# A change to a kernel

A Trainium2 kernel in raw Bass. Each change is traced through the code before it is run; then its result is given, and at the end why.

## The inputs

From the reference program:

~~~python
D_MODEL = 1024
BATCH = 1
SEQ = 256
DEPTH = 2
N_A = DEPTH // 2
N_B = DEPTH - N_A
CONV_W = 3
HEAD_DIM = 64
N_HEADS = D_MODEL // HEAD_DIM
N_KV_HEADS = 4
GROUP = N_HEADS // N_KV_HEADS
WINDOW = 128
BLOCK = 128
ROT_DIM = HEAD_DIM // 4
ROPE_THETA = 500000.0
D_FF = ((8 * D_MODEL // 3 + 255) // 256) * 256
EPS = 1e-6
NEG = -1e30
DEPTH_2 = 1
MLA_HEADS = 8
Q_LORA_RANK = 256
KV_LORA_RANK = 128
QK_NOPE_DIM = 64
QK_ROPE_DIM = 32
V_HEAD_DIM = 64
MLA_SCALE = (QK_NOPE_DIM + QK_ROPE_DIM) ** -0.5
Q_BLOCK = 128
RET_HEADS = 8
RET_HEAD_DIM = 64
RET_CHUNK = 128
D_MIX = MLA_HEADS * V_HEAD_DIM + RET_HEADS * RET_HEAD_DIM
D_FF_2 = 2816
ROPE_THETA_2 = 10000.0
IN_SIZES = (Q_LORA_RANK, KV_LORA_RANK, QK_ROPE_DIM,
            RET_HEADS * RET_HEAD_DIM, RET_HEADS * RET_HEAD_DIM,
            RET_HEADS * RET_HEAD_DIM, RET_HEADS * RET_HEAD_DIM)
D_IN = sum(IN_SIZES)
SPLIT_POINTS = tuple(int(s) for s in np.cumsum(IN_SIZES)[:-1])
_drawn_inputs = setup_inputs
def setup_inputs(seed=0):
    out = dict(first_inputs(seed))
    for name, value in second_inputs(seed + 1).items():
        if name != "x":
            out[name + "_2"] = value
    return out
def setup_inputs(seed=0):
    import zlib
    import numpy as np
    out = dict(_drawn_inputs(seed))
    spreads = {}
    factors = {'b_sinks': 4.022,
     'ffn1_norm_2': 8.0,
     'mix_norm_2': 7.213,
     'q_norm_2': 8.0,
     'kv_norm_2': 8.0,
     'ffn2_norm_2': 23.341}
    for name, (base, spread) in spreads.items():
        noise = np.random.default_rng([zlib.crc32(name.encode()), seed]).standard_normal(out[name].shape)
        drawn = base * np.exp(spread * noise) if base else spread * noise
        out[name] = __import__('jax').numpy.asarray(drawn.astype(out[name].dtype))
    for name, factor in factors.items():
        out[name] = (out[name] * factor).astype(out[name].dtype)
    return out
~~~

## The kernel

This version passes the check below. Parts that the changes do not touch are left out, as marked.

~~~python
import math
from contextlib import ExitStack
import numpy as np
import concourse.bass as bass
from concourse import mybir
F32 = mybir.dt.float32
F32R = mybir.dt.float32r
BF16 = mybir.dt.bfloat16
I32 = mybir.dt.int32
ALU = mybir.AluOpType
ACT = mybir.ActivationFunctionType
AX = mybir.AxisListType
P = 128
D = 1024
KT = D // P
# ... lines 16 to 30 left out
class Phase:
    def __init__(self, mixer, index, first_chunk, first_block):
        self.mixer, self.index = mixer, index
        self.nb, self.cols, self.kd = (8, 384, 1) if mixer else (11, 512, 2)
# ... lines 35 to 54 left out
B_INDEX, C_INDEX, LAST = 2, 5, 7
# ... lines 56 to 83 left out
def walk_prep(step, t, phase):
    step("turn", t, phase)
    step("parts", t, phase)
# ... lines 87 to 89 left out
def walk_block_step(ph, s, shift, step, freed):
# ... lines 91 to 110 left out
    if s == 1:
        step("parts", 1, ph.index)
# ... lines 113 to 140 left out
def walk_last_follower(ph, step, freed):
    b = ph.nb - 1
    g = ph.g_chunk(b)
    early = 0 if ph.mixer else 2
    step("R", g, early, 0)
    step("G", 1, b, 0)
    step("turn", 0, ph.index + 1)
    step("D", 1, b - 1, 0)
    step("parts", 0, ph.index + 1)
    freed += [*range(g + early, g + ph.cg), *range(ph.d_chunk(b - 1), ph.d_chunk(b - 1) + ph.kd)]
    step("T", 1, b, 0)
    if ph.mixer:
        step("Y", 1, b, 0)
    refill(step, freed, 2 if ph.mixer else 3)
def last_product(ph, step, freed):
    step("D", 1, ph.nb - 1, 0)
    step("tail", 1, ph.index)
    freed += range(ph.d_chunk(ph.nb - 1), ph.d_chunk(ph.nb - 1) + ph.kd)
def walk_mixer(ph, step, freed):
# ... lines 160 to 162 left out
    step("tail", 0, ph.index)
    step("join", 0, ph.index)
    walk_last_follower(ph, step, freed)
def walk_ffn_step(ph, s, shift, step, freed, open_end=None):
    step("G", 0, s, shift)
    if s == 0:
        if open_end:
# ... lines 170 to 172 left out
            step("join", 1, ph.index - 1)
            refill(step, freed, 2)
        else:
            walk_prep(step, 1, ph.index)
# ... lines 177 to 179 left out
    if s == 1 and open_end:
        walk_prep(step, 1, ph.index)
# ... lines 182 to 200 left out
def walk_ffn(eng, ph, step, trips, freed, open_end=None):
# ... lines 202 to 204 left out
    with eng.Fori(0, trips) as turn:
# ... lines 206 to 210 left out
    if ph is FFN4:
# ... lines 212 to 216 left out
        step("finish",)
        return
    step("D", 0, last, 0)
    step("tail", 0, ph.index)
    step("join", 0, ph.index)
    step("T", 1, last - 1, 0)
    walk_last_follower(ph, step, freed)
def walk_attention(step, freed, open_end):
# ... lines 225 to 237 left out
    step("second", 0)
    projects(0, 0, range(1, 4))
    step("join", 1, FFN1.index)
    project(1, 0, 0)
    walk_prep(step, 1, B_INDEX)
    refill(step, freed)
    projects(1, 0, range(1, 4))
    step("second", 1)
    step("rope", 0, 0)
# ... lines 247 to 254 left out
    step("S", 0)
    refill(step, freed, 1)
    step("E", 0)
    step("rope", 1, 0)
# ... lines 259 to 263 left out
    step("rope", 0, 1)
# ... lines 265 to 267 left out
    step("S", 1)
# ... lines 269 to 277 left out
    step("S", 2)
# ... lines 279 to 285 left out
    step("rope", 1, 1)
    step("PT", 2, 0)
    step("PT", 2, 1)
    step("S", 3)
# ... lines 290 to 301 left out
    step("S", 4)
# ... lines 303 to 305 left out
    for kt in range(3, 6):
# ... lines 307 to 311 left out
    step("S", 5)
    step("E", 5)
    step("PV", 4)
    for kt in range(6, 8):
# ... lines 316 to 321 left out
    step("tail", 0, B_INDEX)
# ... lines 323 to 327 left out
    step("join", 0, B_INDEX)
    output(1, 4)
    refill(step, freed, 1)
    walk_prep(step, 0, B_INDEX + 1)
    for kt in range(5, 7):
        output(1, kt)
    refill(step, freed, 4)
def walk_latent(step, freed, open_end):
# ... lines 336 to 350 left out
    step("join", 1, FFN3.index)
    refill(step, freed, 1)
    projects(0, 0, range(1, 4))
    walk_prep(step, 1, C_INDEX)
    refill(step, freed)
    projects(1, 0)
    step("LAT", 0)
# ... lines 358 to 364 left out
    step("LAT", 1)
# ... lines 366 to 387 left out
    for v in range(1, 8):
# ... lines 389 to 394 left out
        if v in (2, 6):
            step("VC", v // 4)
        if v == 4:
            step("RROPE", 1, 1)
        if v in (2, 4, 6):
            step("decay", v // 2 - 1)
# ... lines 401 to 410 left out
    for hd in range(3, 6):
        step("decay", hd)
# ... lines 413 to 417 left out
    step("decay", 6)
# ... lines 419 to 421 left out
    step("decay", 7)
# ... lines 423 to 439 left out
    step("GNvar", 0)
# ... lines 441 to 446 left out
    step("GNvar", 1)
# ... lines 448 to 460 left out
    for kt in range(4, 8):
        output(0, kt)
    step("tail", 0, C_INDEX)
    step("join", 0, C_INDEX)
    for kt in range(4, 6):
        output(1, kt)
    refill(step, freed, 1)
    walk_prep(step, 0, C_INDEX + 1)
    for kt in range(6, 8):
        output(1, kt)
    step("tail", 1, C_INDEX)
    step("join", 1, C_INDEX)
    refill(step, freed, 2)
def walk(eng, step):
# ... lines 475 to 478 left out
    step("parts", 0, 0)
# ... lines 480 to 493 left out
    def end_of_attention():
        step("O", 1, KT - 1)
        freed.append(B_WO + KT - 1)
        step("tail", 1, B_INDEX)
    walk_ffn(eng, FFN1, lambda *a: step(*a, ph=FFN1), 4, freed, lambda: end_of(MIX))
    walk_attention(lambda *a: step(*a, ph=None), freed, lambda: end_of(FFN1))
    walk_ffn(eng, FFN2, lambda *a: step(*a, ph=FFN2), 4, freed, end_of_attention)
    walk_ffn(eng, FFN3, lambda *a: step(*a, ph=FFN3), 4, freed, lambda: end_of(FFN2))
    walk_latent(lambda *a: step(*a, ph=None), freed, lambda: end_of(FFN3))
    walk_ffn(eng, FFN4, lambda *a: step(*a, ph=FFN4), 3, freed)
def two_pi_parts():
    parts, rest = [], 2 * math.pi
    for _ in range(5):
        unit = 2.0 ** (math.floor(math.log2(rest)) - 6)
        parts.append(math.floor(rest / unit) * unit)
        rest -= parts[-1]
    return parts
def build(nc, x_in, stream, consts_in, table_in, pos_in, posts_in, out):
    with ExitStack() as ctx:
        def sem(name):
            return ctx.enter_context(nc.semaphore(name))
        def rows2(name):
            return [sem(f"{name}{t}") for t in range(2)]
# ... lines 517 to 528 left out
        xTh = [place(f"xTh{t}", [P, KT, P], F32R) for t in range(2)]
        xTl = [place(f"xTl{t}", [P, KT, P], F32R) for t in range(2)]
# ... lines 531 to 552 left out
        hg = [place(f"hg{t}", [P, D], F32) for t in range(2)]
# ... lines 554 to 566 left out
        x2h = [place(f"x2h{t}", [P, KT, P], F32R) for t in range(2)]
        x2l = [place(f"x2l{t}", [P, KT, P], F32R) for t in range(2)]
# ... lines 569 to 624 left out
        cos2 = cosT.rearrange("p (t f) -> p t f", t=2)
        sin2 = sinT.rearrange("p (t f) -> p t f", t=2)
        lg_r2, lg_ax, lg_e, lg_s, lg_z, lg_p, lg = (decay_t[:, i, :] for i in range(7))
        pD = [ctx.enter_context(nc.psum_tensor(f"pD{t}", [P, D], F32)) for t in range(2)]
        pG = [ctx.enter_context(nc.psum_tensor(f"pG{t}", [P, 512], F32)) for t in range(2)]
        pT = [ctx.enter_context(nc.psum_tensor(f"pT{t}", [P, 512], F32)) for t in range(2)]
        w_loaded = [sem(f"w_loaded{i}") for i in range(RAW)]
        early_loaded = [sem(f"early_loaded{i}") for i in range(EARLY)]
        w_high_done = sem("w_high_done")
        w_split = sem("w_split")
        w_freed = sem("w_freed")
        first_loaded = [sem(f"first_loaded{i}") for i in range(FIRST)]
        first_done1, warm_ready = sem("first_done1"), sem("warm_ready")
        x0_loaded, x1_loaded = sem("x0_loaded"), sem("x1_loaded")
        ident_loaded, tables_loaded = sem("ident_loaded"), sem("tables_loaded")
        post_loaded = sem("post_loaded")
        out_by_act, out_by_dve, out_stored = sem("out_by_act"), sem("out_by_dve"), sem("out_stored")
# ... lines 642 to 648 stand in the diff
        cuT_ready, conv_done, ah_ready, aT_ready = (rows2(n) for n in ("cuT_ready", "conv_done", "ah_ready", "aT_ready"))
        halo_zero = sem("halo_zero")
        aB_ready, aF_moved = rows2("aB_ready"), rows2("aF_moved")
        q_done0 = sem("q_done0")
        qkv_ready, rope_done, qkT_psum = rows2("qkv_ready"), sem("rope_done"), rows2("qkT_psum")
        kqT_act, kqT_dve = rows2("kqT_act"), rows2("kqT_dve")
        s_done, sm_ready, p_ready, pn_ready = sem("s_done"), sem("sm_ready"), sem("p_ready"), sem("pn_ready")
        sink_set = sem("sink_set")
        pT_psum, pT_ready, pv_done = sem("pT_psum"), sem("pT_ready"), sem("pv_done")
        aoh_ready, aoT_ready = (rows2(n) for n in ("aoh_ready", "aoT_ready"))
        x_done0, u_done0 = sem("x_done0"), sem("u_done0")
        x_out, lat_ss, lr_ready = rows2("x_out"), sem("lat_ss"), sem("lr_ready")
        latT_psum, latf_ready, lath_ready, latT_ready = (sem(n) for n in ("latT_psum", "latf_ready", "lath_ready", "latT_ready"))
        u_out, mqk_ready, mT_psum = rows2("u_out"), rows2("mqk_ready"), sem("mT_psum")
        mqT_ready, mkT_ready = rows2("mqT_ready"), rows2("mkT_ready")
        ms_psum, mmax_ready, mp_ready = sem("ms_psum"), sem("mmax_ready"), sem("mp_ready")
        mpT_psum, mpT_ready, mpv_done = sem("mpT_psum"), sem("mpT_ready"), sem("mpv_done")
        mn_ready, vm_ready, vc_ready = sem("mn_ready"), sem("vm_ready"), sem("vc_ready")
        rrope_done = rows2("rrope_done")
        rT_psum, rqT_ready, rkT_ready = sem("rT_psum"), sem("rqT_ready"), sem("rkT_ready")
        dm_exp, dm_ready = sem("dm_exp"), sem("dm_ready")
        rs_psum, sd_ready, rpv_done = sem("rs_psum"), sem("sd_ready"), sem("rpv_done")
        rgate, silu_ready = sem("rgate"), sem("silu_ready")
        gn_var, gn_r, gs_ready = sem("gn_var"), sem("gn_r"), sem("gs_ready")
        sq_ready, var_psum, ros_ready, yo_ready = sem("sq_ready"), sem("var_psum"), sem("ros_ready"), sem("yo_ready")
        catT_psum, cath_ready, catT_ready = (rows2(n) for n in ("catT_psum", "cath_ready", "catT_ready"))
        trig_ready, sincos_ready = sem("trig_ready"), sem("sincos_ready")
        pool_chain, ve_chain = sem("pool_chain"), sem("ve_chain")
        ax_ready, e_ready, lg_ready = sem("ax_ready"), sem("e_ready"), sem("lg_ready")
        def slot(c):
            return c % RING * CHUNK
        def raw_of(c):
            if RAW <= c < RAW + EARLY:
                return early[:, (c - RAW) * CHUNK:(c - RAW + 1) * CHUNK]
# ... lines 683 to 690 stand in the diff
            return b == (ph.nb - 1 if t else 0)
        def network(ph):
            return (FFN1, FFN2, FFN3, FFN4).index(ph)
        def turned_act(ph, t, b):
            if turned_by_pe(ph, t, b):
                return pT[t][:, 0:256].rearrange("p (k a r) -> p k a r", k=2, a=4)
            return aF[t][:].rearrange("p (a k r) -> p k a r", a=4, k=2)
        def moved_block(ph, t, b, shift):
            return network(ph) * (ph.nb - 1) + b + t + shift * (RING // (ph.cg + ph.kd))
        def branch_done(eng, t, k, half):
            if half == 0:
                eng.wait_ge(d_half[t], k + 1)
            elif t == 0:
                eng.wait_ge(d_done0, k + 1)
            else:
                eng.wait_ge(w_freed, [FFN1.first_chunk, B_FIRST, FFN2.first_chunk, FFN3.first_chunk,
                                      C_FIRST, FFN4.first_chunk, N_CHUNKS][k])
# ... lines 708 to 715 left out
        def proj_done(eng, j, t):
            if t == 0:
                eng.wait_ge(q_done0, j + 1)
            else:
                eng.wait_ge(w_freed, B_FIRST + 4 * (j + 1))
        def x_product(eng, i, t):
            if t == 0:
                eng.wait_ge(x_done0, i + 1)
            else:
                eng.wait_ge(w_freed, C_X[i] + 4)
        block = ctx.enter_context(nc.Block())
        @block.sync
        def _(sp):
# ... lines 729 to 758 left out
            def finish(ph):
                for ready, count, t, half in ((out_by_act, 1, 0, 0), (out_by_act, 2, 0, 1), (out_by_dve, 1, 1, 1)):
                    sp.wait_ge(ready, count)
                    sp.dma_start(out_half(t, half), hg[t][:, 512 * half:512 * half + 512]).then_inc(out_stored, 16)
                sp.wait_ge(out_stored, 64)
            steps = dict(start=start, fill=fill, R=refill, V=V, finish=finish)
            walk(sp, lambda name, *a, ph=None: steps[name](*a, ph) if name in steps else None)
        @block.gpsimd
        def _(pool):
# ... lines 768 to 783 left out
            def tables():
# ... lines 785 to 789 left out
                for unit in (4096.0, 1.0):
                    link(pool.tensor_scalar(kang, ang, 1.0 / (unit * 2 * math.pi), magic, ALU.mult, ALU.add))
                    link(pool.tensor_scalar(kang, kang, magic, None, ALU.subtract))
# ... lines 793 to 798 left out
                link(pool.tensor_scalar(cang, cang, 3.1415925, -3.1415925, ALU.min, ALU.max))
                pool.tensor_scalar(ang, ang, 3.1415925, -3.1415925, ALU.min, ALU.max).then_inc(trig_ready, 1)
                dec = table[:, T_DECAY:T_DECAY + 16]
                link(pool.tensor_scalar(lg_r2, dec, -1.0, 0.0, ALU.mult, ALU.max))
                link(pool.tensor_scalar(lg_ax, dec, 0.0, None, ALU.max))
                pool.tensor_tensor(lg_ax, lg_ax, lg_r2, ALU.add).then_inc(ax_ready, 1)
            def log_decays():
                pool.wait_ge(e_ready, 1)
                link(pool.tensor_scalar(lg_s, lg_e, 2.0, None, ALU.add))
                link(pool.tensor_tensor(lg_s, lg_s, one_neg, ALU.pow))
                link(pool.tensor_tensor(lg_s, lg_s, lg_e, ALU.mult))
                link(pool.tensor_tensor(lg_z, lg_s, lg_s, ALU.mult))
                link(pool.tensor_scalar(lg_p, lg_z, 1.0 / 17, 1.0 / 15, ALU.mult, ALU.add))
                for n in (13, 11, 9, 7, 5, 3, 1):
                    link(pool.tensor_tensor(lg_p, lg_p, lg_z, ALU.mult))
                    link(pool.tensor_scalar(lg_p, lg_p, 1.0 / n, None, ALU.add))
                link(pool.tensor_tensor(lg_p, lg_p, lg_s, ALU.mult))
# ... lines 816 to 825 stand in the diff
                if t == 1 and p == B_INDEX + 1:
                    log_decays()
            def tail(t, k, ph):
                if k < POST_NORMS:
                    pool.wait_ge(pss_ready[t], 2 * (k + 1))
                    link(pool.tensor_scalar(pms[t], pss[t][:, 0:1], pss[t][:, 1:2], EPS, ALU.add, ALU.add))
                    pool.tensor_tensor(prr[t], pms[t], half_neg[:, 0:1], ALU.pow).then_inc(pr_ready[t], 1)
                    if t == 1:
                        pool.wait_ge(h_ready[0], 2 * (k + 1))
                        pool.wait_ge(h_ready[1], 2 * (k + 1))
                        pool.dma_start(post[:], posts_in[k + 1].partition_broadcast(P)).then_inc(post_loaded, 16)
            def rope(t, part, ph):
                if t == 0 and part == 0:
                    return
                pool.wait_ge(qkv_ready[t], 2 + part)
                n = 8 if part else 12
                qk = qkv[t][:, (1024 if part else 256):(1536 if part else 1024)].rearrange("p (a f) -> p a f", f=HD)
# ... lines 843 to 850 left out
                pool.tensor_tensor(a, tmp[0], tmp[1], ALU.subtract).then_inc(rope_done, 1)
                pool.tensor_tensor(b, tmp[2], tmp[3], ALU.add).then_inc(rope_done, 1)
            def S(n, ph):
# ... lines 854 to 861 left out
            def LAT(t, ph):
# ... lines 863 to 866 left out
            def VC(t, ph):
                pool.wait_ge(vm_ready, t + 1)
                z = rv[t][:].rearrange("p (a f) -> p a f", f=HD)
                pool.tensor_tensor(z, z, gn[t][:, 0, :].unsqueeze(2).broadcast_to([P, RET_HEADS, HD]), ALU.subtract).then_inc(vc_ready, 1)
            def decay(hd, ph):
                pool.wait_ge(dm_exp, 3 * (hd + 1))
                pool.tensor_tensor(dm[hd][:, P:2 * P], dm[hd][:, P:2 * P], dtmp[hd % 2][:], ALU.mult).then_inc(dm_ready, 1)
            def GNvar(part, ph):
                g = gn[part]
                pool.wait_ge(gn_var, part + 1)
                pool.tensor_tensor(g[:, 3, :], g[:, 2, :], half_neg, ALU.pow).then_inc(gn_r, 1)
            def finish(ph):
                def weighted(t, cols):
                    return pool.tensor_tensor(hg[t][:, cols], h[t][:, cols], post[:, cols], ALU.mult)
                pool.wait_ge(post_loaded, 16 * (POST_NORMS + 1))
                pool.wait_ge(end_m, 1)
                pool.tensor_tensor(rr[0], ms[0], half_neg[:, 0:1], ALU.pow).then_inc(end_r, 1)
                pool.wait_ge(h_ready[1], 2 * FFN4.index + 1)
# ... lines 885 to 891 stand in the diff
                    steps[name](*args, ph)
            walk(NoLoop(), lambda name, *a, ph=None: None if name in in_loop else step(name, *a, ph=ph))
        @block.scalar
        def _(sc):
            def split_high(c, static, shift):
                if RAW <= static < RAW + EARLY:
                    sc.wait_ge(early_loaded[static - RAW], 16)
                else:
                    loads = static // RAW + 1 - (EARLY // RAW if static >= RAW else 0)
                    sc.wait_ge(w_loaded[static % RAW], 16 * loads + shift * (16 * RING // RAW))
                if static >= RING:
                    sc.wait_ge(w_freed, c - RING + 1)
                sc.activation(w_high[:, slot(static):slot(static) + CHUNK], raw_of(static), ACT.Copy).then_inc(w_high_done, 1)
            def refill(first, n, shift, ph):
                for c in range(first + RING, first + RING + n):
                    if c < N_CHUNKS:
                        split_high(c + shift * RING, c, shift)
# ... lines 909 to 914 left out
                for c in range(first, first + n):
                    split_high(c, c, 0)
            def square(t, p, half):
                if p == 0:
                    sc.wait_ge(x1_loaded if t else x0_loaded, 16)
                else:
                    sc.wait_ge(h_ready[t], 2 * (p - 1) + half + 1)
                cols = slice(512 * half, 512 * half + 512)
                sc.activation(junk[t][:, cols], h[t][:, cols], ACT.Square, scale=D ** -0.5,
                              accum_out=ss[t][:, half:half + 1]).then_inc(ss_ready[t], 1)
            def high_parts(t, high, n):
                for half in range(2):
                    sc.wait_ge(hg_ready[t], n + half + 1)
                    sc.activation(high[t][:, 4 * half:4 * half + 4, :].rearrange("p k r -> p (k r)"),
                                  hg[t][:, 512 * half:512 * half + 512], ACT.Copy).then_inc(xh_ready[t], 1)
            def turn(t, p, ph):
                square(t, p, 0)
# ... lines 932 to 942 stand in the diff
                left, right, third, fourth = slice(0, 512), slice(512, 1024), slice(512, 768), slice(768, 1024)
                square(0, LAST, 0)
                square(0, LAST, 1)
                square(1, LAST, 0)
                sc.wait_ge(h_ready[1], 2 * (LAST - 1) + 2)
                sc.activation(junk[1][:, third], h[1][:, third], ACT.Square, scale=D ** -0.5,
                              accum_out=ss[1][:, 1:2]).then_inc(ss_ready[1], 1)
                sc.wait_ge(h_ready[1], 2 * (LAST - 1) + 3)
                sc.activation(junk[1][:, fourth], h[1][:, fourth], ACT.Square, scale=D ** -0.5,
                              accum_out=ss_end).then_inc(ss_ready[1], 1)
                sc.wait_ge(end_r, 1)
                scaled(0, left).then_inc(out_by_act, 1)
                scaled(0, right).then_inc(out_by_act, 1)
                sc.wait_ge(end_w, 1)
                sc.wait_ge(end_r, 2)
                scaled(1, left).then_inc(out_by_act, 1)
                sc.wait_ge(out_by_act, 3)
                sc.dma_start(out_half(1, 0), hg[1][:, left]).then_inc(out_stored, 16)
            def tail(t, k, ph):
# ... lines 962 to 967 left out
            def G(t, b, shift, ph):
# ... lines 969 to 971 left out
                elif ph.mixer and b == 0:
# ... lines 973 to 975 left out
                if b == 0:
                    sc.wait_ge(r_ready[t], ph.index + 1)
                sc.activation(gate[t][:], pG[t][:, 0:256], ACT.Copy if ph.mixer else ACT.Silu,
                              scale=rr[t]).then_inc(gate_ready[t], 1)
            def T(t, b, shift, ph):
                if ph.mixer:
# ... lines 982 to 1008 left out
            def proj(j, t, c, ph):
                if c == 3:
                    proj_done(sc, j, t)
                    if j == 0:
                        sc.wait_ge(r_ready[t], B_INDEX + 1)
# ... lines 1014 to 1040 left out
            def AT(t, a, ph):
                sc.wait_ge(pv_done, 3 * a + (3 if t else 1))
                sc.activation(xTh[t][:, 4 * a:4 * a + 4, :].rearrange("p k r -> p (k r)"),
                              pv_bank(t, a), ACT.Copy).then_inc(aoh_ready[t], 1)
            def X(i, t, c, ph):
                if c == 3 and i < 4:
                    x_product(sc, i, t)
                    if i == 0:
                        sc.wait_ge(r_ready[t], C_INDEX + 1)
                    dst = [lat[t][:], rqk[t][:, 0:512], rqk[t][:, 512:1024], rv[t][:]][i]
                    sc.activation(dst, pD[t][:, 0:LATENT if i == 0 else 512], ACT.Copy, scale=rr[t]).then_inc(x_out[t], 1)
            def LAT(t, ph):
# ... lines 1053 to 1098 left out
            def decay(hd, ph):
# ... lines 1100 to 1118 left out
            def MAT(t, ph):
                x_product(sc, 4, t)
                sc.wait_ge(mpv_done, 4 * (t + 1))
                sc.activation(xTh[t][:, 0:4, :].rearrange("p k r -> p (k r)"), pD[t][:, 512:1024], ACT.Copy).then_inc(cath_ready[t], 1)
# ... lines 1123 to 1128 left out
            def RY(t, ph):
                sc.wait_ge(yo_ready, t + 1)
                sc.activation(xTh[t][:, 4:8, :].rearrange("p k r -> p (k r)"), yo[t][:], ACT.Copy).then_inc(cath_ready[t], 1)
            steps = dict(start=start, exp_table=exp_table, fill=fill, R=refill, turn=turn, parts=parts, second=second, finish=finish,
                         tail=tail, G=G, T=T, Y=Y, proj=proj, QKT=QKT, E=E, PT=PT, AT=AT, X=X, LAT=LAT, U=U, MT=MT, ME=ME, MPT=MPT, RT=RT, decay=decay, gate=gate_r, silu=silu, MAT=MAT, SQ=SQ, RY=RY)
            walk(sc, lambda name, *a, ph=None: steps[name](*a, ph) if name in steps else None)
        @block.vector
        def _(ve):
# ... lines 1137 to 1142 left out
            def split_low(c, static):
                ve.wait_ge(w_high_done, c + 1)
                ve.tensor_tensor(w_low[:, slot(static):slot(static) + CHUNK], raw_of(static),
                                 w_high[:, slot(static):slot(static) + CHUNK].bitcast(F32), ALU.subtract).then_inc(w_split, 1)
            def refill(first, n, shift, ph):
                for c in range(first + RING, first + RING + n):
                    if c < N_CHUNKS:
                        split_low(c + shift * RING, c)
            def start(ph):
                ve.memset(warm[:], 0.0).then_inc(warm_ready, 1)
                ve.wait_ge(ident_loaded, 16)
            def sinks():
                ve.wait_ge(tables_loaded, 48)
                chain(ve.tensor_scalar(nsink[:], table[:, T_SINK:T_SINK + 16], -1.0, None, ALU.mult))
            def fill(first, n, ph):
                for c in range(first, first + n):
                    split_low(c, c)
            def gained(t, col, n):
                for half in range(2):
                    ve.wait_ge(hT_psum[t], n + half + 1)
                    g = feats[:, col + 4 * half:col + 4 * half + 4].unsqueeze(2).broadcast_to([P, 4, P])
# ... lines 1164 to 1186 stand in the diff
                def added(t, cols, branch):
                    return ve.scalar_tensor_tensor(h[t][:, cols], branch, 0.5, h[t][:, cols],
                                                   ALU.mult, ALU.add).then_inc(h_ready[t], 1)
                def weighted(t, cols):
                    return ve.tensor_tensor(hg[t][:, cols], h[t][:, cols], post[:, cols], ALU.mult)
                ve.wait_ge(post_loaded, 16 * (POST_NORMS + 1))
                for half, cols in enumerate((left, right)):
                    branch_done(ve, 0, k, half)
                    added(0, cols, pD[0][:, cols])
                    ve.wait_ge(h_ready[0], 2 * k + half + 1)
                    chain(weighted(0, cols))
                joined()
                branch_done(ve, 1, k, 0)
                added(1, left, pD[1][:, left])
                ve.wait_ge(ss_ready[0], 2 * (LAST + 1))
                ve.tensor_scalar(ms[0], ss[0][:, 0:1], ss[0][:, 1:2], EPS, ALU.add, ALU.add).then_inc(end_m, 1)
                ve.wait_ge(d_quarter, 1)
# ... lines 1204 to 1213 left out
                ve.scalar_tensor_tensor(hg[1][:, right], h[1][:, right], rr[1], post[:, right],
                                        ALU.mult, ALU.mult).then_inc(out_by_dve, 1)
            def tail(t, k, ph):
                if k < POST_NORMS:
                    ve.wait_ge(post_loaded, 16 * (k + 1))
                    for half in range(2):
                        cols = slice(512 * half, 512 * half + 512)
                        ve.wait_ge(pss_ready[t], 2 * k + half + 1)
                        chain(ve.tensor_tensor(hg[t][:, cols], pD[t][:, cols], post[:, cols], ALU.mult))
            def join(t, k, ph):
# ... lines 1224 to 1226 left out
                for half in range(2):
# ... lines 1228 to 1230 left out
                    branch, factor = (hg, prr[t]) if k < POST_NORMS else (pD, 1.0 if k == C_INDEX else 0.5)
                    ve.scalar_tensor_tensor(h[t][:, cols], branch[t][:, cols], factor, h[t][:, cols],
                                            ALU.mult, ALU.add).then_inc(h_ready[t], 1)
            def G(t, b, shift, ph):
                n = ph.first_block + b + 1 + shift * (RING // (ph.cg + ph.kd))
                ve.wait_ge(gate_ready[t], n)
                if ph.mixer:
# ... lines 1238 to 1248 left out
            def T(t, b, shift, ph):
                n = ph.first_block + b + 1 + shift * (RING // (ph.cg + ph.kd))
                if ph.mixer:
# ... lines 1252 to 1261 left out
                else:
                    ve.wait_ge(ah_ready[t], n)
                    ve.tensor_tensor(aTl[t][:].rearrange("p k (a r) -> p k a r", a=4), turned_act(ph, t, b),
                                     aTh[t][:].rearrange("p k (a r) -> p k a r", a=4).bitcast(F32), ALU.subtract).then_inc(aT_ready[t], 1)
            def Y(t, b, shift, ph):
                ve.wait_ge(ah_ready[t], ph.first_block + b + 1)
                ve.tensor_tensor(aTl[t][:, 0, :], yT[t][:], aTh[t][:, 0, :].bitcast(F32), ALU.subtract).then_inc(aT_ready[t], 1)
            def rope(t, part, ph):
# ... lines 1270 to 1278 left out
                ve.tensor_tensor(a, rtmp[0][:], rtmp[1][:], ALU.subtract).then_inc(rope_done, 1)
# ... lines 1280 to 1284 left out
            def S(n, ph):
# ... lines 1286 to 1306 left out
            def AT(t, a, ph):
                ve.wait_ge(aoh_ready[t], a + 1)
                ve.tensor_tensor(xTl[t][:, 4 * a:4 * a + 4, :].rearrange("p k r -> p (k r)"), pv_bank(t, a),
                                 xTh[t][:, 4 * a:4 * a + 4, :].rearrange("p k r -> p (k r)").bitcast(F32),
                                 ALU.subtract).then_inc(aoT_ready[t], 1)
            def LAT(t, ph):
# ... lines 1313 to 1316 left out
                ve.tensor_tensor(latTl[:], latf[:], latTh[:].bitcast(F32), ALU.subtract).then_inc(latT_ready, 1)
# ... lines 1318 to 1341 left out
            def sums(x1, x2, tmp):
                joined()
                chain(ve.tensor_tensor(x1, tmp[0], tmp[1], ALU.subtract))
# ... lines 1345 to 1377 left out
            def VC(t, ph):
# ... lines 1379 to 1398 left out
            def GNvar(part, ph):
# ... lines 1400 to 1412 left out
            def MAT(t, ph):
                ve.wait_ge(cath_ready[t], 1)
                ve.tensor_tensor(xTl[t][:, 0:4, :].rearrange("p k r -> p (k r)"), pD[t][:, 512:1024],
                                 xTh[t][:, 0:4, :].rearrange("p k r -> p (k r)").bitcast(F32), ALU.subtract).then_inc(catT_ready[t], 1)
            def RL(t, ph):
                ve.wait_ge(cath_ready[t], 2)
                ve.tensor_tensor(xTl[t][:, 4:8, :].rearrange("p k r -> p (k r)"), yo[t][:],
                                 xTh[t][:, 4:8, :].rearrange("p k r -> p (k r)").bitcast(F32), ALU.subtract).then_inc(catT_ready[t], 1)
            steps = dict(start=start, fill=fill, R=refill, turn=turn, parts=parts, second=second, finish=finish, tail=tail, join=join, G=G, V=V, T=T, Y=Y,
                         rope=rope, QKT=QKT, S=S, N=N, AT=AT, LAT=LAT, U=U, RROPE=RROPE, RSUM=RSUM, MT=MT, MS=MS, MN=MN, VC=VC, RT=RT, RM=RM, GNvar=GNvar, GNout=GNout,
                         MAT=MAT, RY=RY, RL=RL)
            walk(ve, lambda name, *a, ph=None: steps[name](*a, ph) if name in steps else None)
        @block.tensor
        def _(pe):
# ... lines 1427 to 1438 left out
            def first(t, kt0, kt1, ph):
                for kt in range(kt0, kt1):
                    if kt % 4 == 0:
                        pe.wait_ge(hg_ready[t], kt // 4 + 1)
# ... lines 1443 to 1445 left out
                    mm = pe.matmul(pG[t][:, 0:MIX.cols], hg[t][:, kt * P:(kt + 1) * P],
                                   first_w[:, kt * MIX.cols:(kt + 1) * MIX.cols], start=kt == 0, stop=kt == KT - 1)
                if kt1 == KT:
                    mm.then_inc(first_done1 if t else g_done0, 1)
            def turn(t, p, ph):
                for kt in range(KT):
                    if kt % 4 == 0:
                        if p == 0:
                            pe.wait_ge(x1_loaded if t else x0_loaded, 16)
                        else:
                            pe.wait_ge(h_ready[t], 2 * (p - 1) + kt // 4 + 1)
                    mm = turned((pG, pT)[kt // 4][t][:, kt % 4 * P:(kt % 4 + 1) * P], h[t][:, kt * P:(kt + 1) * P])
                    if kt % 4 == 3:
                        mm.then_inc(hT_psum[t], 1)
            def G(t, b, shift, ph):
                if ph.mixer and b == 0:
                    return
                c0 = ph.g_chunk(b)
                have = 0
# ... lines 1465 to 1472 stand in the diff
                    mm = three_passes(pG[t][:, 0:ph.cols], xTh[t][:, kt, :], xTl[t][:, kt, :], slot(c0 + kt * ph.cols // CHUNK) + kt * ph.cols % CHUNK, ph.cols,
                                      kt == 0, kt == KT - 1)
                    have = need
                    if t == 1 and (kt + 1) * ph.cols // CHUNK > kt * ph.cols // CHUNK:
                        mm.then_inc(w_freed, 1)
                    if t == 0 and kt == KT - 1:
                        mm.then_inc(g_done0, 1)
            def T(t, b, shift, ph):
                if not ph.mixer and not turned_by_pe(ph, t, b):
                    return
                pe.wait_ge(act_ready[t], ph.first_block + b + 1)
                if ph.mixer:
                    turned(pT[t][:, 0:P], gate[t][:, 0:P])
                    turned(pT[t][:, P:2 * P], act[t][:, 0:P]).then_inc(actT_psum[t], 1)
                else:
                    turned(pT[t][:, 0:P], act[t][:, 0:P])
                    turned(pT[t][:, P:2 * P], act[t][:, P:2 * P]).then_inc(actT_psum[t], 1)
# ... lines 1490 to 1501 left out
                    mm = three_passes(pD[t][:, 512 * half:512 * half + 512], aTh[t][:, k, :], aTl[t][:, k, :],
                                      slot(c) + 512 * half, 512, b == 0 and k == 0, last and k == ph.kd - 1)
                    if t == 1 and half == 1:
                        mm.then_inc(w_freed, 1)
                    elif last and k == ph.kd - 1:
                        mm.then_inc(d_done0 if half else d_half[t], 1)
                for quarter in (2, 3) if ends else ():
                    dst = pT[0][:, 0:256] if quarter == 3 else pD[1][:, 512:768]
                    for k in range(ph.kd):
                        mm = three_passes(dst, aTh[t][:, k, :], aTl[t][:, k, :], slot(ph.d_chunk(b) + k) + 256 * quarter, 256,
                                          quarter == 3 and k == 0, k == ph.kd - 1)
                        if quarter == 3:
                            mm.then_inc(w_freed, 1)
                        elif k == ph.kd - 1:
                            mm.then_inc(d_quarter, 1)
            def proj(j, t, c, ph):
# ... lines 1518 to 1526 stand in the diff
                for i in range(2):
                    kt = 2 * c + i
                    mm = three_passes(dst, high[t][:, kt, :], low[t][:, kt, :], slot(w) + 512 * i, 512, kt == 0, kt == KT - 1)
                if t == 1:
                    mm.then_inc(w_freed, 1)
                elif c == 3:
                    mm.then_inc(q_done0, 1)
            def QKT(t, part, ph):
                pe.wait_ge(rope_done, 2 * (2 * part + t + 1))
                if part == 0:
                    for i in range(2):
                        mm = turned(pD[t][:, P * i:P * (i + 1)], qkv[t][:, 256 + P * i:256 + P * (i + 1)])
                    mm.then_inc(qkT_psum[t], 1)
                for i in range(4):
                    first = 512 + 512 * part + P * i
                    mm = turned((pG[t][:] if part else pD[t][:, 512:1024])[:, i * P:(i + 1) * P], qkv[t][:, first:first + P])
                mm.then_inc(qkT_psum[t], 1)
# ... lines 1544 to 1550 stand in the diff
                if n in (3, 4):
                    pe.wait_ge(kqT_dve[t], 2)
                if n >= 1:
                    pe.wait_ge(sm_ready, 2 * n)
                for x in range(count):
                    for p in range(2):
                        part = slice(HD * p, HD * p + HD)
                        mm = pe.matmul(pT[p][:, P * keys * x:P * keys * (x + 1)], qT[t][part, 4 * a + first + x, :],
                                       kT[part, a, 0:P * keys], start=True, stop=True)
                mm.then_inc(s_done, 1)
            def PT(n, p, ph):
                count, keys = heads_of(n)[3:]
                pe.wait_ge(pn_ready, 2 * n + p + 1)
                if n in (2, 3) and p == 0:
                    pe.wait_ge(aoT_ready[n - 2], 1)
                for kt in range(keys):
                    for x in range(count):
# ... lines 1568 to 1582 left out
            def out_product(t, kt, w):
                for half in range(2):
                    mm = three_passes(pD[t][:, 512 * half:512 * half + 512], xTh[t][:, kt, :], xTl[t][:, kt, :],
                                      slot(w) + 512 * half, 512, kt == 0, kt == KT - 1)
                    if kt == KT - 1 and half == 0:
                        mm.then_inc(d_half[t], 1)
                if t == 1:
                    mm.then_inc(w_freed, 1)
                elif kt == KT - 1:
                    mm.then_inc(d_done0, 1)
            def O(t, kt, ph):
                if kt % 4 == 0:
                    pe.wait_ge(aoT_ready[t], kt // 4 + 1)
                if kt == 0 and t == 1:
                    turned_copied(SETS - 2)
                if t == 0:
                    pe.wait_ge(w_split, B_WO + kt + 1)
                out_product(t, kt, B_WO + kt)
# ... lines 1601 to 1607 stand in the diff
                if t == 0:
                    pe.wait_ge(w_split, w + 1)
                for k in range(2):
                    kt = 2 * c + k
                    mm = three_passes(pD[t][:, 0:n], xTh[t][:, kt, :], xTl[t][:, kt, :], slot(w) + 512 * k, n, kt == 0, kt == KT - 1)
                if t == 1:
                    mm.then_inc(w_freed, 1)
                elif c == 3:
                    mm.then_inc(x_done0, 1)
            def LAT_(t, ph):
                pe.wait_ge(x_out[t], 1)
                for k in range(3):
                    mm = turned(pD[t][:, 512 + P * k:512 + P * (k + 1)], lat[t][:, P * k:P * (k + 1)])
                mm.then_inc(latT_psum, 1)
            def U(t, ph):
                pe.wait_ge(latT_ready, t + 1)
                if t == 1:
# ... lines 1625 to 1631 stand in the diff
                        pe.wait_ge(w_split, w + 1)
                    for half in range(2):
                        if k < 2:
                            mm = three_passes((pG, pT)[half][0][:, 0:384], latTh[:, k, :], latTl[:, k, :], slot(w) + 384 * half, 384,
                                              k == 0, k == 1)
                        else:
                            mm = three_passes((pG, pT)[half][1][:], latTh[:, k, :], latTl[:, k, :], slot(w) + 512 * half, 512, True, True)
                    if t == 1:
                        mm.then_inc(w_freed, 1)
                if t == 0:
                    mm.then_inc(u_done0, 1)
            def MT(t, ph):
                pe.wait_ge(mqk_ready[t], 2)
                for i, src in enumerate((mq, mk)):
                    for hd in range(MLA_HEADS):
                        mm = turned((pG, pT)[hd // 4][i][0:QK, hd % 4 * P:(hd % 4 + 1) * P], src[:, hd, :])
                    mm.then_inc(mT_psum, 1)
# ... lines 1649 to 1738 left out
            steps = dict(start=start, turn=turn, first=first, G=G, D=Dn, T=T, proj=proj, QKT=QKT, S=S, PT=PT, PV=PV, O=O, X=X, LAT=LAT_,
                         U=U, MT=MT, MS=MS, MPT=MPT, MPV=MPV, RT=RT, RS=RS, RPV=RPV, VAR=VAR, GT=GT, Oc=Oc)
            walk(pe, lambda name, *a, ph=None: steps[name](*a, ph) if name in steps else None)
# ... lines 1742 to 1744 left out
def weight_chunks(w):
    parts = []
# ... lines 1747 to 1751 left out
    def blocks(ph, inputs, output):
        found = {}
        wide = ph.cols // len(inputs)
        for b in range(ph.nb):
# ... lines 1756 to 1758 left out
            for k in range(ph.kd):
                q = np.arange(P)
                rows = P * b + q if ph.mixer else 2 * P * b + 64 * (q % 4) + 32 * k + q // 4
                found[ph.d_chunk(b) + k] = output[rows]
        parts.extend(found[c] for c in sorted(found))
# ... lines 1764 to 1771 left out
    parts.extend(sliced(np.concatenate([kv[:, 256:], kv[:, :256]], axis=1)))
    order = [head_at(i, p) for i in range(PAIRS) for p in range(2)]
    q = w["b_w_q"][0].reshape(D, HEADS, HD)[:, order, :].reshape(D, D)
    for j in range(2):
        parts.extend(sliced(q[:, 512 * j:512 * j + 512]))
    parts.extend(w["b_w_o"][0].reshape(HEADS, HD, D)[order].reshape(KT, P, D))
# ... lines 1778 to 1780 left out
    parts.extend(sliced(w_in[:, 0:LATENT], 512 - LATENT))
    uq, ukv = w["w_uq_2"][0], w["w_ukv_2"][0].reshape(KV_RANK, MLA_HEADS, 2, HD)
    pad = np.zeros((P, CHUNK - uq.shape[1]), uq.dtype)
    for i in range(4):
        if i == 2:
            parts.extend(np.concatenate([uq[P * k:P * (k + 1)], pad], axis=1) for k in range(2))
            parts.append(ukv.transpose(0, 2, 1, 3).reshape(P, CHUNK))
        parts.extend(sliced(w_in[:, LATENT + 512 * i:LATENT + 512 * (i + 1)]))
    parts.extend(w["w_o_2"][0].reshape(KT, P, D))
    blocks(FFN4, [w["ffn2_w_gate_2"][0], w["ffn2_w_up_2"][0]], w["ffn2_w_down_2"][0])
    return np.ascontiguousarray(np.stack(parts))
# ... lines 1792 to 1836 left out
~~~

## The check

Each version is built for the chip and then run in the instruction-level simulator with its race detector on. The run must end, and the outputs must be finite and agree with the reference within bounds. A version can fail by a data race, a semaphore race, a deadlock, NaN or inf, wrong values, a read of memory that it has not written, or a refusal by the build. The simulator fills memory that was never written with NaN and refuses most reads of bytes that still belong to an earlier tile.

## Change 1, to the kernel above

~~~diff
--- before.py
+++ after.py
@@ -642,7 +642,7 @@
         d_quarter, end_m, end_r, end_w = sem("d_quarter"), sem("end_m"), sem("end_r"), sem("end_w")
         h_ready, ss_ready, r_ready = (rows2(n) for n in ("h_ready", "ss_ready", "r_ready"))
         pss_ready, pr_ready = (rows2(n) for n in ("pss_ready", "pr_ready"))
-        hT_psum, hg_ready, xh_ready, xT_ready = (rows2(n) for n in ("hT_psum", "hg_ready", "xh_ready", "xT_ready"))
+        hT_psum, hg_ready, xh_ready, xT_left, xT_right = (rows2(n) for n in ("hT_psum", "hg_ready", "xh_ready", "xT_left", "xT_right"))
         g_done0, d_done0 = sem("g_done0"), sem("d_done0")
         d_half = rows2("d_half")
         gate_ready, act_ready, actT_psum = (rows2(n) for n in ("gate_ready", "act_ready", "actT_psum"))
@@ -683,8 +683,11 @@
             return raw[:, c % RAW * CHUNK:(c % RAW + 1) * CHUNK]
         def out_half(t, half):
             return out[P * t:P * (t + 1), 512 * half:512 * half + 512]
-        def xT_base(p):
-            return 2 * p + (2 if p > B_INDEX else 0)
+        def x_number(p, second=0):
+            return p + second + (1 if p > B_INDEX else 0)
+        def x_made(eng, t, number, halves=(0, 1)):
+            for half in halves:
+                eng.wait_ge((xT_left, xT_right)[half][t], number + 1)
         def freed_by(ph, b, out_part):
             return ph.d_chunk(b) + ph.kd if out_part else ph.g_chunk(b) + ph.cg
         def turned_by_pe(ph, t, b):
@@ -816,10 +819,21 @@
                 link(pool.tensor_scalar(lg_p, lg_p, 2.0, None, ALU.mult))
                 link(pool.tensor_tensor(lg_p, lg_p, lg_r2, ALU.add))
                 pool.tensor_scalar(lg, lg_p, -1.0, None, ALU.mult).then_inc(lg_ready, 1)
+            def low_right(t, high, low, number):
+                pool.wait_ge(xh_ready[t], 2 * number + 2)
+                pool.tensor_tensor(low[t][:, 4:8, :].rearrange("p k r -> p (k r)"), hg[t][:, 512:1024],
+                                   high[t][:, 4:8, :].rearrange("p k r -> p (k r)").bitcast(F32),
+                                   ALU.subtract).then_inc(xT_right[t], 1)
+            def second(t, ph):
+                low_right(t, x2h, x2l, x_number(B_INDEX, 1))
             def parts(t, p, ph):
+                if p > 0:
+                    low_right(t, xTh, xTl, x_number(p))
                 pool.wait_ge(ss_ready[t], 2 * (p + 1))
                 link(pool.tensor_scalar(ms[t], ss[t][:, 0:1], ss[t][:, 1:2], EPS, ALU.add, ALU.add))
                 pool.tensor_tensor(rr[t], ms[t], half_neg[:, 0:1], ALU.pow).then_inc(r_ready[t], 1)
+                if p == 0:
+                    low_right(t, xTh, xTl, x_number(p))
                 if t == 1 and p == 0:
                     load_tables()
                     tables()
@@ -885,7 +899,7 @@
                 weighted(1, slice(0, 512)).then_inc(end_w, 1)
                 pool.wait_ge(end_m, 2)
                 pool.tensor_tensor(rr[1], ms[1], half_neg[:, 0:1], ALU.pow).then_inc(end_r, 1)
-            steps = {f.__name__: f for f in (start, parts, finish, tail, rope, S, LAT, VC, decay, GNvar)}
+            steps = {f.__name__: f for f in (start, parts, second, finish, tail, rope, S, LAT, VC, decay, GNvar)}
             in_loop = ("G", "D", "T", "Y", "R")
             def step(name, *args, ph=None):
                 if name in steps:
@@ -932,11 +946,11 @@
                 if p == 0:
                     square(t, p, 1)
             def parts(t, p, ph):
-                high_parts(t, xTh, xT_base(p))
+                high_parts(t, xTh, 2 * x_number(p))
                 if p > 0:
                     square(t, p, 1)
             def second(t, ph):
-                high_parts(t, x2h, xT_base(B_INDEX) + 2)
+                high_parts(t, x2h, 2 * x_number(B_INDEX, 1))
             def scaled(t, cols):
                 return sc.activation(hg[t][:, cols], hg[t][:, cols], ACT.Copy, scale=rr[t])
             def finish(ph):
@@ -1164,23 +1178,21 @@
                     ve.tensor_tensor(hg[t][:, 512 * half:512 * half + 512].rearrange("p (k r) -> p k r", k=4),
                                      (pG, pT)[half][t][:].rearrange("p (k r) -> p k r", k=4), g,
                                      ALU.mult).then_inc(hg_ready[t], 1)
-            def low_parts(t, high, low, n):
-                for half in range(2):
-                    ve.wait_ge(xh_ready[t], n + half + 1)
-                    ve.tensor_tensor(low[t][:, 4 * half:4 * half + 4, :].rearrange("p k r -> p (k r)"),
-                                     hg[t][:, 512 * half:512 * half + 512],
-                                     high[t][:, 4 * half:4 * half + 4, :].rearrange("p k r -> p (k r)").bitcast(F32),
-                                     ALU.subtract).then_inc(xT_ready[t], 1)
+            def low_left(t, high, low, number):
+                ve.wait_ge(xh_ready[t], 2 * number + 1)
+                ve.tensor_tensor(low[t][:, 0:4, :].rearrange("p k r -> p (k r)"), hg[t][:, 0:512],
+                                 high[t][:, 0:4, :].rearrange("p k r -> p (k r)").bitcast(F32),
+                                 ALU.subtract).then_inc(xT_left[t], 1)
             def turn(t, p, ph):
                 if p == 1 and t == 0:
                     sinks()
                 gained(t, GAIN[p], 2 * p)
             def parts(t, p, ph):
-                low_parts(t, xTh, xTl, xT_base(p))
+                low_left(t, xTh, xTl, x_number(p))
             def second(t, ph):
-                ve.wait_ge(xT_ready[t], xT_base(B_INDEX) + 2)
+                x_made(ve, t, x_number(B_INDEX))
                 gained(t, GAIN["q"], 2 * B_INDEX)
-                low_parts(t, x2h, x2l, xT_base(B_INDEX) + 2)
+                low_left(t, x2h, x2l, x_number(B_INDEX, 1))
             def finish(ph):
                 k = FFN4.index
                 left, right, fourth = slice(0, 512), slice(512, 1024), slice(768, 1024)
@@ -1465,8 +1477,8 @@
                 if b and not ph.mixer:
                     pe.wait_ge(act_ready[t], ph.first_block + b + shift * (RING // (ph.cg + ph.kd)))
                 for kt in range(KT):
-                    if b == 0 and kt % 4 == 0:
-                        pe.wait_ge(xT_ready[t], xT_base(ph.index) + kt // 4 + 1)
+                    if b == (1 if ph.mixer else 0) and kt % 4 == 0:
+                        x_made(pe, t, x_number(ph.index), (kt // 4,))
                     need = ((kt + 1) * ph.cols - 1) // CHUNK + 1
                     if need > have and t == 0:
                         pe.wait_ge(w_split, c0 + need + shift * RING)
@@ -1518,9 +1530,9 @@
                 dst = pG[t][:] if j == 2 else pD[t][:, 512 * j:512 * j + 512]
                 high, low = (x2h, x2l) if j else (xTh, xTl)
                 if c % 2 == 0:
-                    pe.wait_ge(xT_ready[t], xT_base(B_INDEX) + (2 if j else 0) + c // 2 + 1)
+                    x_made(pe, t, x_number(B_INDEX, 1 if j else 0), (c // 2,))
                 if j == 2 and c == 0:
-                    pe.wait_ge(xT_ready[t], xT_base(B_INDEX) + 4)
+                    x_made(pe, t, x_number(B_INDEX, 1))
                 w = B_FIRST + 4 * j + c
                 if t == 0:
                     pe.wait_ge(w_split, w + 1)
@@ -1544,7 +1556,7 @@
             def S(n, ph):
                 t, a, first, count, keys = heads_of(n)
                 if n == 0:
-                    pe.wait_ge(xT_ready[1], xT_base(B_INDEX) + 4)
+                    x_made(pe, 1, x_number(B_INDEX, 1))
                 if n in (0, 1):
                     pe.wait_ge(kqT_act[t], 1)
                     pe.wait_ge(kqT_dve[t], 1)
@@ -1601,7 +1613,7 @@
             def X(i, t, c, ph):
                 n = LATENT if i == 0 else 512
                 if i == 0 and c % 2 == 0:
-                    pe.wait_ge(xT_ready[t], xT_base(C_INDEX) + c // 2 + 1)
+                    x_made(pe, t, x_number(C_INDEX), (c // 2,))
                 if c == 0 and i > 0:
                     pe.wait_ge(x_out[t], i)
                 w = C_X[i] + c
@@ -1625,7 +1637,7 @@
                     pe.wait_ge(mqT_ready[0], 2)
                     pe.wait_ge(mkT_ready[0], 2)
                 else:
-                    pe.wait_ge(xT_ready[1], xT_base(C_INDEX) + 2)
+                    x_made(pe, 1, x_number(C_INDEX))
                 for k in range(3):
                     w = C_U + k
                     if t == 0:
~~~

### Trace

1. Hunks in order.
 - Semaphores: the pair `xT_ready` becomes the pairs `xT_left` and `xT_right`.
 - `xT_base` becomes `x_number`, and `x_made` waits for `number + 1` per half.
 - GpSimd gains `low_right` (reads `hg` and the high part, writes columns 4:8 of `xTl` or `x2l`), called in `parts` and in a new `second`. The dictionary gains `second`.
 - ScalarE: the `high_parts` arguments are rewritten.
 - VectorE: `low_parts` becomes `low_left`, and `second` waits with `x_made`.
 - TensorE: `G`, `proj`, `S`, `X` and `U` use `x_made`. In `G` the mixer test moves to `b == 1`.

2. Numbering. `x_number` for p = 0, 1, 2 is 0, 1, 2. The second set at B_INDEX is 3. p = 3 gives 4, p = 5 gives 6, p = 6 gives 7. Twice that is 0, 2, 4, 6, 8, 12, 14. The old base gave 2p for p up to 2, then base(2)+2 = 6, and 8, 12, 14 for p = 3, 5, 6. The `high_parts` thresholds on `hg_ready` are therefore unchanged. `xh_ready[t]` rises by 2 per set: left waits for 2n+1, right for 2n+2. Each half semaphore gains one per set, and `number + 1` is 1, 2, ..., 8. The counts agree.

3. Semaphore race? `xT_left[t]` is incremented only by VectorE's `low_left` and `xT_right[t]` only by GpSimd's `low_right`, each in set order. The two engines share no count, so no threshold can be met by the wrong half. The old name has no use left in the printed lines. Two more semaphores are needed; the printed declarations, with modest array sizes, stay under the 256 on the core, of which some are reserved.

4. Legality on GpSimd. Both inputs and the output of `low_right` lie in SBUF: `hg`, a bitcast of `xTh` or `x2h`, and `xTl` or `x2l`. Each is [128, 512] after the rearrange. No PSUM operand appears, which the Trainium skill's GPSIMD engine reference forbids. The high tile comes from another engine, and `xh_ready` guards it, so no core reads what a neighbouring core wrote without a wait.

5. Does the high part exist before the right subtraction? ScalarE writes columns 4:8 after `hg_ready`, then raises `xh_ready` to 2n+2. That count also implies VectorE wrote `hg` columns 512:1024. Both sources are covered.

6. Who may overwrite `hg` while GpSimd still reads it? VectorE's waits used to close this. In `second`, `x_made(ve, t, x_number(B_INDEX))` waits for both halves before `gained` rewrites `hg`. In `tail`, VectorE writes `hg` after `pss_ready`, which follows TensorE's finished branch. TensorE reached that branch after `x_made` on both halves: `G` for the feed-forward phases, `proj` with j of 1 or 2 for set 3, `X` for set 6. In the next `turn`, `gained` waits for `hT_psum`, behind `h_ready`, which follows the same branch. This holds for t = 0 and t = 1, because `x_made` is not conditional on t.

7. The mixer is the odd case. TensorE's `G` returns for `ph.mixer and b == 0`, so the old `b == 0` test never waited there. With the right half on another engine, would block 1 read `xTl` unordered? The test is now `b == (1 if ph.mixer else 0)`, so at b = 1, kt = 0 waits `xT_left[t] >= 1` and kt = 4 waits `xT_right[t] >= 1`. Block 0 uses `hg` itself through `first`. Later blocks follow in queue order. Closed by that line.

8. Overwriting `xTl` and `xTh` columns 4:8. GpSimd's write of the next set waits for `xh_ready`, behind `hg_ready`, `hT_psum` and TensorE's turn, issued after `h_ready` showed the former phase's product complete. TensorE matmuls complete in order, so its old reads are over. In the other direction, `AT` in attention rewrites `xTh` and `xTl` after `pv_done` and `aoh_ready`; set 2 had been waited for by VectorE's `second`. `RY` and `RL` come after the X products, which waited for set 6.

9. Deadlock on GpSimd's queue? For p > 0, `parts` waits for `xh_ready` and then `ss_ready`; ScalarE issues `high_parts` before `square(t, p, 1)`, the same order. For p = 0 both squares are in `turn`, before `parts`, and GpSimd takes the statistic first. ScalarE's high parts do not wait for `r_ready`. No cycle.

10. A harder case is `tail(1, k)` on GpSimd, which waits for `h_ready[1] >= 2(k+1)`, made by VectorE's `join(1, k)`. In attention, `second(0)` precedes `join(1, FFN1)`. VectorE's `second(0)` needs set 2 of t = 0, from GpSimd's `parts(0, 2)`, issued in `walk_last_follower` before that tail. VectorE then does `gained` and `low_left` and reaches the join without needing right set 3. The join's factor comes from `pr_ready`, raised earlier in the tail than the blocking waits. GpSimd is freed and performs `second(0)`. Only projections with j >= 1 need set 3; the intervening `projects(0, 0, range(1, 4))` appears to be j = 0, though the helper is left out. No cycle in the printed lines.

11. Bank reuse waits. `proj` with j = 2 overwrites `pG[t]` after `x_made` on the whole of set 3. `S(0)` overwrites `pT` after the same for t = 1. `U` waits for set 6 of t = 1. A completed set implies `gained` had read both banks. Old counts base+4 and base+2 become both halves at number + 1: equivalent.

12. Loops. GpSimd walks with `NoLoop`, and `parts` and `second` are not in `in_loop`. Their thresholds hold no shift and are issued once per phase, outside the repeated body as far as the printed walks show.

13. The `place` calls for attention scratch are left out, so an alias of `hg[1]` with VectorE scratch after `second(1)` cannot be settled; no printed line shows one.

14. Forecast: the riskiest new access is GpSimd's late read of `hg` and write of `xTl` in the mixer, closed by the `b == 1` wait in `G` and by `x_made` in `second`. No fault follows from the printed lines, so a pass is expected, with hidden aliasing as the remaining risk.

Verdict before the run: it passes the check (chance of passing: 84 in 100).

### Result

The version passed the check. It also gave the right result on a Trainium2 chip.

## Why change 1 passed

A near version failed with a data race:

~~~text
RaceCondition: Single-core race (core 0)
READ(xTl0_54) without proper synchronization with prior op WRITE(xTl0_54) which is Pool instruction #13, but this READ is only synchronized with Pool instructions through #12.
Prior Instruction I-1185 :  PL TensorTensor wait:S[xh_ready0]>=2 out=[dt.float32r@xTl0_54_set+512:[[1024, 128], [1, 512]]] in=[dt.float32@hg0_84_set+512:[[1024, 128], [1, 512]], dt.float32@xTh0_52_set+512:[[1024, 128], [1, 512]]] op=AluOpType.subtract  update:S[xT_right0]++1
[cut]
~~~

From that version to this one:

~~~diff
--- before.py
+++ after.py
@@ -1478,5 +1478,5 @@
                     pe.wait_ge(act_ready[t], ph.first_block + b + shift * (RING // (ph.cg + ph.kd)))
                 for kt in range(KT):
-                    if b == 0 and kt % 4 == 0:
+                    if b == (1 if ph.mixer else 0) and kt % 4 == 0:
                         x_made(pe, t, x_number(ph.index), (kt // 4,))
                     need = ((kt + 1) * ph.cols - 1) // CHUNK + 1
~~~

The weak place is the first mixer phase. TensorE's `G` returns on `if ph.mixer and b == 0:`, because block 0 is multiplied by `first` straight from `hg`. The first TensorE read of `xTl[t]` is therefore in block 1.

In the near version the wait sat under `b == 0`, which the mixer never reaches. GpSimd's subtraction into columns 4:8 was then unordered with block 1. The message names exactly that write: a Pool TensorTensor into `xTl0` at +512 that waits on `xh_ready0` and raises `xT_right0`. It says the READ is synchronized only through Pool #12, while the write is #13. The message cuts off before naming the reader; it is likely TensorE's low-part matmul.

With `b == (1 if ph.mixer else 0)`, `x_made` waits for `xT_left[t] >= 1` at kt = 0 and `xT_right[t] >= 1` at kt = 4.

The kernel before the change had the same dead `b == 0` wait. There VectorE wrote both halves, and TensorE likely got the order through later VectorE increments such as `w_split`, which `split_low` raises from the same queue. Moving one half to GpSimd removed that cover. The deciding rule comes from the message and the code: a cross-engine read needs a wait that covers that write.

The trace in hindsight. The forecast was right, and step 7 decided it: it saw that the old test never waited in the mixer and closed the risk with the `b == 1` wait. It did not say what had covered the dead wait before.

The recounted set numbers 0, 1, 2, 3, 4, 6, 7 and the two extra semaphores agree.

Step 10 rested partly on a left-out helper ("appears to be j = 0"), step 12 on partly printed walks, step 3 on a semaphore total whose array sizes are left out, and step 13 on hidden `place` calls. The simulator pass settles the deadlock and aliasing doubts for the simulator; the chip run separately gave the right result.

To carry over. When part of a buffer's production moves to another engine, find the consumer's first real read and check that a reachable wait covers the new producer; a wait behind an early return may have been dead while the old engine's other semaphores hid it.
